# RWKV value projection and group norm: centring each head's values before the recurrence in place of centring its output

A Trainium2 kernel in Tile, reviewed for correctness before it was run.

## The reference

~~~python
import math
import jax, jax.numpy as jnp
from jax import lax
import numpy as np
D_MODEL = 1024
BATCH = 1
SEQ = 1024
DEPTH = 2
N_MIXERS = 2
N_RWKV_LAYERS = (DEPTH + N_MIXERS - 1) // N_MIXERS
N_DIFF_LAYERS = DEPTH // N_MIXERS
NORM_EPS = 1e-6
RW_HEAD = 64
RW_HEADS = D_MODEL // RW_HEAD
RW_WIDTH = RW_HEADS * RW_HEAD
RW_N_PROJ = 4
RW_N_MIX = 6
DECAY_LORA = max(32, int(round(1.8 * D_MODEL ** 0.5 / 32)) * 32)
ICLR_LORA = max(32, int(round(1.8 * D_MODEL ** 0.5 / 32)) * 32)
GN_EPS = 64e-5
DA_HEADS = 8
DA_QK_DIM = D_MODEL // DA_HEADS // 2
DA_V_DIM = 2 * DA_QK_DIM
DA_WIDTH = DA_HEADS * DA_V_DIM
DA_SUBLN_EPS = 1e-5
ROPE_THETA = 10000.0
Q_BLOCK = 128
PLE_DIM = 256
kernel_name = 'rwkv7_diffattn_interleaved_trunk'
def rms_norm(x, g, eps=NORM_EPS):
    xf = x.astype(jnp.float32)
    y = xf * lax.rsqrt(jnp.mean(xf * xf, axis=-1, keepdims=True) + eps)
    return (y * g.astype(jnp.float32)).astype(x.dtype)
def token_shift(x):
    return jnp.pad(x, ((0, 0), (1, 0), (0, 0)))[:, :-1]
def rwkv7_mixer(h, mu, w_in, w0, w1, w2, a0, a1, a2, k_k, k_a, r_k, ln_w, ln_b, w_out):
    B, S, _ = h.shape
    H, N = RW_HEADS, RW_HEAD
    f32 = jnp.float32
    dx = token_shift(h) - h
    xm = h[:, :, None, :] + dx[:, :, None, :] * mu[:RW_N_PROJ]
    proj = jnp.einsum('bsgd,dgc->bsgc', xm, w_in.reshape(D_MODEL, RW_N_PROJ, RW_WIDTH))
    r, k, v, gate = proj[:, :, 0], proj[:, :, 1], proj[:, :, 2], proj[:, :, 3]
    xw = h + dx * mu[4]
    xa = h + dx * mu[5]
    w_log = -jax.nn.softplus(-(w0 + jnp.tanh(xw @ w1) @ w2).astype(f32)) - 0.5
    decay = jnp.exp(-jnp.exp(w_log))
    a = jax.nn.sigmoid((a0 + (xa @ a1) @ a2).astype(f32))
    kk = (k * k_k).reshape(B, S, H, N).astype(f32)
    kk = kk / jnp.maximum(jnp.sqrt(jnp.sum(kk * kk, axis=-1, keepdims=True)), 1e-12)
    k = k.astype(f32) * (1.0 + (a - 1.0) * k_a.astype(f32))
    def heads(t):
        return t.reshape(B, S, H, N).astype(f32)
    rh, kh, vh, wh, ah = heads(r), heads(k), heads(v), heads(decay), heads(a)
    bh = kk * ah
    def step(state, inp):
        r_t, w_t, k_t, v_t, kk_t, b_t = inp
        sa = jnp.einsum('bhij,bhj->bhi', state, kk_t)
        state = (state * w_t[:, :, None, :] - sa[..., None] * b_t[:, :, None, :]
                 + v_t[..., None] * k_t[:, :, None, :])
        y_t = jnp.einsum('bhij,bhj->bhi', state, r_t)
        return state, y_t
    seq_first = lambda t: jnp.swapaxes(t, 0, 1)
    s0 = jnp.zeros((B, H, N, N), f32)
    _, y = lax.scan(step, s0, (seq_first(rh), seq_first(wh), seq_first(kh),
                               seq_first(vh), seq_first(kk), seq_first(bh)))
    y = jnp.swapaxes(y, 0, 1)
    mean = jnp.mean(y, axis=-1, keepdims=True)
    var = jnp.mean(jnp.square(y - mean), axis=-1, keepdims=True)
    y = ((y - mean) * lax.rsqrt(var + GN_EPS) * ln_w.reshape(H, N).astype(f32)
         + ln_b.reshape(H, N).astype(f32))
    bonus = jnp.sum(rh * kh * r_k.astype(f32), axis=-1, keepdims=True) * vh
    y = (y + bonus).reshape(B, S, RW_WIDTH).astype(h.dtype)
    return (y * jax.nn.silu(gate)) @ w_out
def rope(x, cos, sin):
    half = x.shape[-1] // 2
    x1, x2 = x[..., :half], x[..., half:]
    rot = jnp.concatenate([-x2, x1], axis=-1)
    return (x * cos + rot * sin).astype(x.dtype)
def diff_attn_mixer(h, w_in, lq1, lk1, lq2, lk2, subln, w_out, lambda_init):
    B, S, _ = h.shape
    H, dk, dv = DA_HEADS, DA_QK_DIM, DA_V_DIM
    f32 = jnp.float32
    nb = S // Q_BLOCK
    proj = h @ w_in
    q, k, v, gate = jnp.split(proj, [2 * H * dk, 4 * H * dk, 4 * H * dk + H * dv], axis=-1)
    q = q.reshape(B, S, H, 2, dk)
    k = k.reshape(B, S, H, 2, dk)
    v = v.reshape(B, S, H, dv)
    pos = jnp.arange(S, dtype=f32)
    inv_freq = 1.0 / (ROPE_THETA ** (jnp.arange(0, dk, 2, dtype=f32) / dk))
    ang = pos[:, None] * inv_freq[None, :]
    ang = jnp.concatenate([ang, ang], axis=-1)
    cos = jnp.cos(ang)[:, None, None, :]
    sin = jnp.sin(ang)[:, None, None, :]
    q = rope(q, cos, sin)
    k = rope(k, cos, sin)
    lam = (jnp.exp(jnp.sum(lq1.astype(f32) * lk1.astype(f32)))
           - jnp.exp(jnp.sum(lq2.astype(f32) * lk2.astype(f32))) + lambda_init)
    scale = dk ** -0.5
    qb = q.reshape(B, nb, Q_BLOCK, H, 2, dk).transpose(1, 0, 3, 4, 2, 5)
    kt = k.transpose(0, 2, 3, 1, 4)
    vt = v.transpose(0, 2, 1, 3)
    key_pos = jnp.arange(S)
    def block(args):
        i, qi = args
        s = jnp.einsum('bhcqd,bhckd->bhcqk', qi, kt).astype(f32) * scale
        q_pos = i * Q_BLOCK + jnp.arange(Q_BLOCK)
        s = jnp.where(key_pos[None, :] <= q_pos[:, None], s, -jnp.inf)
        pr = jax.nn.softmax(s, axis=-1)
        att = pr[:, :, 0] - lam * pr[:, :, 1]
        return jnp.einsum('bhqk,bhkd->bhqd', att.astype(vt.dtype), vt)
    o = lax.map(block, (jnp.arange(nb), qb))
    o = o.transpose(1, 0, 3, 2, 4).reshape(B, S, H, dv)
    o = rms_norm(o, subln, DA_SUBLN_EPS) * (1.0 - lambda_init)
    o = o.reshape(B, S, DA_WIDTH)
    return (o * jax.nn.silu(gate)) @ w_out
def setup_inputs(seed: int = 0) -> dict:
    key = jax.random.key(seed)
    ks = iter(jax.random.split(key, 40))
    nrm = lambda shape, s: jax.random.normal(next(ks), shape, jnp.float32) * s
    NA, NB, D, C = N_RWKV_LAYERS, N_DIFF_LAYERS, D_MODEL, RW_WIDTH
    lin = jnp.linspace(0.0, 1.0, C, dtype=jnp.float32)
    return {
        'x': nrm((BATCH, SEQ, D), 1.0),
        'p': nrm((DEPTH, BATCH, SEQ, PLE_DIM), 1.0),
        'rw_norm': 1.0 + nrm((NA, D), 0.05),
        'rw_mu': jax.random.uniform(next(ks), (NA, RW_N_MIX, D), jnp.float32),
        'rw_w_in': nrm((NA, D, RW_N_PROJ * C), D ** -0.5),
        'rw_w0': (-7.0 + 5.0 * lin ** 0.85 + 0.5)[None, :] + nrm((NA, C), 0.1),
        'rw_w1': nrm((NA, D, DECAY_LORA), D ** -0.5),
        'rw_w2': nrm((NA, DECAY_LORA, C), 0.1 * DECAY_LORA ** -0.5),
        'rw_a0': nrm((NA, C), 0.1),
        'rw_a1': nrm((NA, D, ICLR_LORA), D ** -0.5),
        'rw_a2': nrm((NA, ICLR_LORA, C), 0.3 * ICLR_LORA ** -0.5),
        'rw_k_k': 0.85 + nrm((NA, C), 0.05),
        'rw_k_a': 1.0 + nrm((NA, C), 0.05),
        'rw_r_k': nrm((NA, RW_HEADS, RW_HEAD), 0.1),
        'rw_ln_w': 1.0 + nrm((NA, C), 0.05),
        'rw_ln_b': nrm((NA, C), 0.02),
        'rw_w_out': nrm((NA, C, D), C ** -0.5),
        'da_norm': 1.0 + nrm((NB, D), 0.05),
        'da_w_in': nrm((NB, D, 4 * DA_HEADS * DA_QK_DIM + 2 * DA_WIDTH), D ** -0.5),
        'da_lq1': nrm((NB, DA_QK_DIM), 0.1),
        'da_lk1': nrm((NB, DA_QK_DIM), 0.1),
        'da_lq2': nrm((NB, DA_QK_DIM), 0.1),
        'da_lk2': nrm((NB, DA_QK_DIM), 0.1),
        'da_subln': 1.0 + nrm((NB, DA_V_DIM), 0.05),
        'da_w_out': nrm((NB, DA_WIDTH, D), DA_WIDTH ** -0.5),
        'pe_norm': 1.0 + nrm((DEPTH, D), 0.05),
        'pe_w_gate': nrm((DEPTH, D, D), D ** -0.5),
        'pe_w_proj': nrm((DEPTH, PLE_DIM, D), PLE_DIM ** -0.5),
        'final_norm': 1.0 + nrm((D,), 0.05),
    }
def reference(x, p, rw_norm, rw_mu, rw_w_in, rw_w0, rw_w1, rw_w2, rw_a0, rw_a1, rw_a2,
              rw_k_k, rw_k_a, rw_r_k, rw_ln_w, rw_ln_b, rw_w_out,
              da_norm, da_w_in, da_lq1, da_lk1, da_lq2, da_lk2, da_subln, da_w_out,
              pe_norm, pe_w_gate, pe_w_proj, final_norm):
    h = x
    for i in range(DEPTH):
        j = i // N_MIXERS
        if i % N_MIXERS == 0:
            h = h + rwkv7_mixer(rms_norm(h, rw_norm[j]), rw_mu[j], rw_w_in[j], rw_w0[j], rw_w1[j],
                                rw_w2[j], rw_a0[j], rw_a1[j], rw_a2[j], rw_k_k[j], rw_k_a[j],
                                rw_r_k[j], rw_ln_w[j], rw_ln_b[j], rw_w_out[j])
        else:
            lambda_init = 0.8 - 0.6 * math.exp(-0.3 * i)
            h = h + diff_attn_mixer(rms_norm(h, da_norm[j]), da_w_in[j], da_lq1[j], da_lk1[j],
                                    da_lq2[j], da_lk2[j], da_subln[j], da_w_out[j], lambda_init)
        g = jax.nn.sigmoid(rms_norm(h, pe_norm[i]) @ pe_w_gate[i])
        h = h + g * (p[i] @ pe_w_proj[i])
    return rms_norm(h, final_norm)
_drawn_inputs = setup_inputs
def setup_inputs(seed=0):
    import zlib
    import numpy as np
    out = dict(_drawn_inputs(seed))
    spreads = {}
    factors = {'rw_w1': 8.0,
     'rw_w2': 8.0,
     'rw_a0': 3.151,
     'rw_k_k': 3.187,
     'rw_ln_w': 2.747,
     'rw_ln_b': 5.623,
     'da_lq1': 8.0,
     'da_lk1': 8.0,
     'da_lq2': 6.653,
     'da_lk2': 8.0,
     'da_subln': 3.692,
     'pe_norm': 4.604}
    for name, (base, spread) in spreads.items():
        noise = np.random.default_rng([zlib.crc32(name.encode()), seed]).standard_normal(out[name].shape)
        drawn = base * np.exp(spread * noise) if base else spread * noise
        out[name] = __import__('jax').numpy.asarray(drawn.astype(out[name].dtype))
    for name, factor in factors.items():
        out[name] = (out[name] * factor).astype(out[name].dtype)
    return out
~~~

## The kernel before

This version passed the check below.

Parts that the change does not touch are left out, as marked.

~~~python
import math
from contextlib import ExitStack
import numpy as np
import concourse.bass as bass
import concourse.tile as tile
from concourse import mybir
from concourse.masks import make_identity
from concourse._compat import with_exitstack
F32 = mybir.dt.float32
F32R = mybir.dt.float32r
BF16 = mybir.dt.bfloat16
I32 = mybir.dt.int32
AF = mybir.ActivationFunctionType
ALU = mybir.AluOpType
AX = mybir.AxisListType
PSUM = bass.MemoryType.PSUM
DRAM = bass.MemoryType.DRAM
P = 128
D = 1024
SEQ = 1024
KT = D // P
NT = SEQ // P
L = 64
NCH = SEQ // L
LI = 0.8 - 0.6 * math.exp(-0.3)
NEG = -1.0e30
VEC = ["rw_norm", "mu0", "mu1", "mu2", "mu3", "mu4", "mu5", "a0", "k_k", "k_a", "r_k",
       "ln_b", "pe0", "pe1", "da_norm"]
NVEC = len(VEC)
@with_exitstack
def trunk(ctx: ExitStack, tc: tile.TileContext, A, out):
    nc = tc.nc
    V, S, G, T = nc.vector, nc.scalar, nc.gpsimd, nc.tensor
    cp = ctx.enter_context(tc.tile_pool(name="const", bufs=1, reuse_waits="tile"))
    dp = ctx.enter_context(tc.tile_pool(name="scratch", bufs=1, space=DRAM))
    ident = cp.tile([P, P], F32, name="ident")
    make_identity(nc, ident)
    vecs = cp.tile([P, NVEC, KT], F32, name="vecs")
    nc.sync.dma_start(out=vecs, in_=A["vecs"])
    vec = {n: vecs[:, i] for i, n in enumerate(VEC)}
    pp_d = [dp.tile([SEQ, D], F32, name=f"pp_d{i}") for i in range(2)]
    kb_d = dp.tile([KT, P, NCH, 2, L], F32, name="kb_d")
    kkr_d = dp.tile([KT, P, NCH, 2, L], F32, name="kkr_d")
    v_d = dp.tile([SEQ, D], F32, name="v_d")
    sg_d = dp.tile([KT, P, SEQ], F32, name="sg_d")
# ... lines 46 to 56 left out
    def split(hi, lo, src, lo_eng=None):
        S.activation(hi, src, AF.Copy)
        (lo_eng or G).tensor_tensor(out=lo, in0=src, in1=hi.bitcast(F32), op=ALU.subtract)
    def mm3(ps, ah, al, bh, bl, start, stop):
# ... lines 61 to 63 left out
    def turns(ms):
        for a, b in zip(ms, ms[1:]):
            tc.add_manual_dep(b.ins, a.ins.name,
# ... lines 67 to 69 left out
    def copy_alt(o, i):
        alt[0] ^= 1
        if alt[0]:
            S.copy(o, i)
        else:
            V.tensor_copy(out=o, in_=i)
    plast = cp.tile([P, KT, NCH], F32, name="plast")
    ssn = cp.tile([P, NT, 16], F32, name="ssn")
    rn = cp.tile([P, NCH, 2, 4], F32, name="rn")
    bon = cp.tile([P, NT, 16], F32, name="bon")
    HC = NCH // 2
    NX = 3
    GR = ((0,), (1,), (2, 3), (4, 5), (6, 7))
    XB = 16
    NB = lambda nm, **k: tc.tile_pool(name=nm, bufs=1, reuse_waits="tile", **k)
    NP = lambda nm: tc.tile_pool(name=nm, bufs=1, space=PSUM, reuse_waits="tile")
# ... lines 86 to 95 left out
    def ple_half(pp, ly, i, hf, ops, mk, mb=4):
        ph, wh = ops
        ts_, hs = slice(i * P, (i + 1) * P), slice(hf * 512, hf * 512 + 512)
        ps = pp.tile([P, 512], F32, tag="mm", name=f"pps{ly}{i}{hf}", bufs=mb)
# ... lines 100 to 107 left out
    NU = 4
    early, co_l, ps1 = {}, {}, []
    units = {}
    def stage1(st, c):
        j0 = 4 * st
        u = f"{st}_{c}"
        kkr = early["co"].tile([P, 4, P], F32, tag="kkr", name="kkr" + u, bufs=NU)
        kb = early["co"].tile([P, 4, P], F32, tag="kb", name="kb" + u, bufs=2)
        oc = slice((1 - st) * L, (1 - st) * L + L)
        m = (co_l if c % 2 else early)["co"].tile([P, 2, 4, P], F32, tag=f"m{c % 2}", name="m" + u, bufs=2)
        kbn = early["co"].tile([P, 4, P], F32, tag="kbn", name="kbn" + u, bufs=NU)
# ... lines 119 to 124 left out
        def bonus():
            pr = early["co"].tile([P, 4, L], F32, tag="prod", name="pr" + u, bufs=1)
            G.tensor_tensor(out=pr, in0=kkr[:, :, oc], in1=kb[:, :, oc], op=ALU.mult)
            G.tensor_tensor(out=pr, in0=pr, in1=vec["r_k"][:, j0:j0 + 4].unsqueeze(2).to_broadcast([P, 4, L]),
                            op=ALU.mult)
            pt = ps1[0].tile([P, 2, P], F32, tag=ps1[1], name="prt" + u, bufs=2)
# ... lines 131 to 134 left out
            for b in range(2):
                V.tensor_reduce(out=bo[:, :, b], in_=pt[64 * b:64 * b + 64].rearrange("p a (h l) -> p a h l", h=2),
                                axis=AX.X, op=ALU.add)
        def turn():
            kbp = early["co"].tile([P, 4, P], F32, tag="kbp", name="kbp" + u, bufs=1)
            G.tensor_tensor(out=kbp, in0=kb, in1=plast[:, j0:j0 + 4, c:c + 1].to_broadcast([P, 4, P]),
                            op=ALU.mult)
            pt = ps1[0].tile([P, 4, P], F32, tag=ps1[1], name="kbt" + u, bufs=2)
            for p_ in range(4):
                T.transpose(pt[:, p_], kbp[:, p_], ident)
            S.copy(kbn, pt)
        def mh():
            pm = [ps1[0].tile([P, 4, P], F32, tag=ps1[1], name=f"pm{h}{u}", bufs=2) for h in range(2)]
# ... lines 148 to 153 left out
            for h in range(2):
                V.tensor_tensor(out=m[:, h], in0=pm[h],
                                in1=early["mmask"][:, st:st + 1].to_broadcast([P, 4, P]), op=ALU.mult)
        return [(load, 0), (turn, 430), (mh, 850), (bonus, 430)]
    with NB("ab") as ab, NP("psab") as pp:
        hT = ab.tile([P, KT, SEQ + 1], F32, name="hT")
        G.memset(hT[:, :, 0:1], 0.0)
        cA = ab.tile([P, 6, KT], F32, name="cA")
        cB = ab.tile([P, 6, KT], F32, name="cB")
# ... lines 163 to 165 left out
        ha0 = ab.tile([P, KT], F32, name="ha0")
        G.tensor_scalar(out=ha0, in0=vec["a0"], scalar1=0.5, scalar2=None, op0=ALU.mult)
        hka = ab.tile([P, KT], F32, name="hka")
        G.tensor_scalar(out=hka, in0=vec["k_a"], scalar1=0.5, scalar2=None, op0=ALU.mult)
        hka1 = ab.tile([P, KT], F32, name="hka1")
        G.tensor_scalar(out=hka1, in0=vec["k_a"], scalar1=-0.5, scalar2=1.0, op0=ALU.mult, op1=ALU.add)
        half = lambda hf: slice(hf * 512, hf * 512 + 512)
        def xslot(nm, n=512):
            return (ab.tile([P, 513], F32R, tag="xmh", name=nm + "h", bufs=XB)[:, 0:n],
                    ab.tile([P, 513], F32R, tag="xml", name=nm + "l", bufs=XB)[:, 0:n])
        def wraw(nm):
            return ab.tile([P, D], F32, tag="wr", name=nm, bufs=2)
        def wpair(nm):
            return (ab.tile([P, D], F32R, tag="wh", name=nm + "h", bufs=3),
                    ab.tile([P, D], F32R, tag="wl", name=nm + "l", bufs=3))
        def make_xm(g, kt, hf):
            h, lo = xslot(f"xm{g}_{kt}_{hf}")
            t = ab.tile([P, 512], F32, tag="xmt", name=f"xmt{g}_{kt}_{hf}", bufs=3)
# ... lines 184 to 186 left out
            else:
                S.activation(t, hc, AF.Copy, scale=cA[:, g, kt:kt + 1])
            V.scalar_tensor_tensor(out=t, in0=hT[:, kt, half(hf)], scalar=cB[:, g, kt:kt + 1], in1=t,
                                   op0=ALU.mult, op1=ALU.add)
# ... lines 191 to 200 left out
        def dense_T(g, src, xm, ev, nxt, tick=lambda: None):
            new = [None, None]
            for jp in range(KT // 2):
                w = [wload(f"w{g}_{2 * jp + q}", src[2 * jp + q].rearrange("p k c -> p (k c)")) for q in range(2)]
                for hf in range(2):
                    for q in range(2):
                        ps = pp.tile([P, 512], F32, tag="mm", name=f"d{g}{2 * jp + q}{hf}", bufs=4)
# ... lines 208 to 217 left out
        tri = ab.tile([P, P], F32, name="tri")
        with NB("pl") as pl:
            ss0 = pl.tile([P, NT], F32, name="ss0")
            ms0 = pl.tile([P, NT], F32, name="ms0")
            rs0 = pl.tile([P, NT], F32, name="rs0")
            t0 = pl.tile([P, NT], F32, name="t0")
            def xload(i):
                xt = pl.tile([P, D], F32, tag="x", name=f"x{i}", bufs=4)
                nc.sync.dma_start(out=xt, in_=A["x"][i * P:(i + 1) * P, :])
                return xt
            def xnorm(ts, xs):
                xn = []
                for i, xt in zip(ts, xs):
                    n = pl.tile([P, D], F32, tag="xn", name=f"xn{i}", bufs=3)
                    S.activation(n, xt, AF.Square, accum_out=ss0[:, i:i + 1])
                    xn.append(n)
                cs = slice(ts[0], ts[-1] + 1)
                mean_eps(ms0[:, cs], ss0[:, cs], D, 1e-6)
                rsqrt(rs0[:, cs], ms0[:, cs], t0[:, cs])
                for i, xt, n in zip(ts, xs, xn):
                    V.tensor_scalar(out=n, in0=xt, scalar1=rs0[:, i:i + 1], scalar2=None, op0=ALU.mult)
                    for hf in range(2):
                        ps = pp.tile([P, 4, P], F32, tag="tr", name=f"xtr{i}_{hf}", bufs=2)
# ... lines 241 to 250 left out
            pst = lambda nm: pl.tile([P, 512], F32, tag="ppo", name=nm, bufs=4)
            raws = ["wr", "wr", "wh", "wl"]
            def pmk(nm, dt):
                if dt is F32:
                    tag = raws.pop(0)
                    return ab.tile([P, D], F32, tag=tag, name=nm, bufs=2 if tag == "wr" else 3)
                return pl.tile([P, D], dt, name=nm)
# ... lines 258 to 268 left out
            for nm, cf in (("c", cA), ("p", cB)):
                t = wraw("lw" + nm).rearrange("p (k c) -> p k c", c=P)
                for g in range(2):
                    gs = slice(g * L, g * L + L)
                    V.tensor_tensor(out=t[:, :, gs], in0=wa[:, :, gs],
                                    in1=cf[:, 4 + g].unsqueeze(2).to_broadcast([P, KT, L]), op=ALU.mult)
                h, lo = wpair("lws" + nm)
                split(h, lo, t.rearrange("p k c -> p (k c)"))
# ... lines 277 to 280 left out
        with NB("cpool") as cpl:
            C = cpl.tile([P, KT, NCH, L + 1], F32, name="C")
            G.memset(C[:, :, :, 0:1], 0.0)
            hida = cpl.tile([P, SEQ], F32R, name="hida")
            a2h = cpl.tile([P, D], F32R, name="a2h")
            a2l = cpl.tile([P, D], F32R, name="a2l")
            with NB("lo") as lw:
                KW = L + 33
                hidw = lw.tile([P, SEQ], F32R, name="hidw")
                hid1 = lw.tile([KW, SEQ], F32R, name="hid1")
                w2h = lw.tile([P, D], F32R, name="w2h")
                w2l = lw.tile([KW, D], F32R, name="w2l")
                G.memset(hid1[L:KW].bitcast(F32), 1.0)
                G.memset(w2l[L:KW].bitcast(F32), 0.0)
                def sgt(nm):
                    return lw.tile([P, D], F32, tag="sg", name=nm, bufs=2)
                r = sgt("w2r")
                nc.sync.dma_start(out=r[0:L + 1], in_=A["w2"])
                for o in (0, L):
                    S.copy(w2h[o:o + L], r[0:L])
                V.tensor_tensor(out=w2l[0:L], in0=r[0:L], in1=w2h[0:L].bitcast(F32), op=ALU.subtract)
                S.copy(w2l[L:L + 1], r[L:L + 1])
                V.tensor_tensor(out=w2l[L + 32:KW], in0=r[L:L + 1], in1=w2l[L:L + 1].bitcast(F32), op=ALU.subtract)
                def lora(hf):
                    ps = pp.tile([P, 512], F32, tag="mm", name=f"hid{hf}", bufs=4)
# ... lines 306 to 313 left out
                    t = ab.tile([P, 512], F32, tag="xmt", name=f"hidt{hf}", bufs=3)
                    S.activation(t[0:L], ps[0:L], AF.Tanh)
                    hh = half(hf)
                    S.copy(hid1[0:L, hh], t[0:L])
                    S.copy(hidw[0:L, hh], t[0:L])
                    V.tensor_tensor(out=hidw[L:P, hh], in0=t[0:L], in1=hid1[0:L, hh].bitcast(F32), op=ALU.subtract)
                    S.copy(hida[L:P, hh], ps[L:P])
                    V.tensor_tensor(out=hida[0:L, hh], in0=ps[L:P], in1=hida[L:P, hh].bitcast(F32), op=ALU.subtract)
                    return early_xm
                def decay(i):
                    sg = sgt(f"dec{i}")
                    for hf in range(2):
                        ps = pp.tile([P, 512], F32, tag="aux", name=f"z{i}{hf}", bufs=2)
# ... lines 327 to 331 left out
                    for hf in range(2):
                        ps = pp.tile([P, 4, 2, L], F32, tag="tr", name=f"cs{i}{hf}", bufs=2)
# ... lines 334 to 339 left out
                def a2_parts():
                    r = sgt("a2r")
                    for o in (0, L):
                        nc.sync.dma_start(out=r[o:o + L], in_=A["a2"])
                    S.copy(a2h, r)
                    G.tensor_tensor(out=a2l[L:P], in0=r[L:P], in1=a2h[L:P].bitcast(F32), op=ALU.subtract)
                for hf in range(2):
# ... lines 347 to 354 left out
            with NB("kr") as a3:
                def tmp(nm):
                    return a3.tile([P, HC, L], F32, tag="tmp", name=nm, bufs=6)
                held = []
                def ev_k(j, hf, ps):
# ... lines 360 to 364 left out
                    pa = pp.tile([P, 512], F32, tag="aux", name=f"a{j}{hf}", bufs=2)
# ... lines 366 to 378 left out
                    kk = tmp(f"kk{j}{hf}")
                    S.activation(kk, ps3, AF.Copy, scale=vec["k_k"][:, jj])
                    V.tensor_scalar(out=a, in0=a, scalar1=-0.5, scalar2=-0.5, op0=ALU.mult, op1=ALU.add)
                    kb = a3.tile([P, HC, 2, L], F32, tag="kb", name=f"kb{j}{hf}", bufs=2)
# ... lines 383 to 391 left out
                def ev_k2():
# ... lines 393 to 395 left out
                    pt = pp.tile([P, 8, L], F32, tag="tr", name=f"kst{j}{hf}", bufs=2)
                    sf = sq.rearrange("p c l -> p (c l)")
                    for q in range(4):
                        T.transpose(pt[:, 2 * q:2 * q + 2].rearrange("p a b -> p (a b)"), sf[:, q * P:(q + 1) * P],
                                    ident)
                    V.tensor_reduce(out=ssn[:, hf * 4:hf * 4 + 4, 2 * j:2 * j + 2],
                                    in_=pt.rearrange("p (q h) l -> p q h l", h=2), axis=AX.X, op=ALU.add)
                def norms():
                    ev_k2()
                    V.tensor_scalar(out=ssn, in0=ssn, scalar1=1e-24, scalar2=None, op0=ALU.max)
                    V.reciprocal(ssn, ssn)
                    for st in range(2):
                        o = 64 * st
                        for par in range(2):
                            V.tensor_copy(
                                out=rn[o:o + 64].rearrange("p (t two) h j -> p two t j h", two=2)[:, par],
                                in_=ssn[par * 64:par * 64 + 64, :, st * 8:st * 8 + 8].rearrange(
                                    "p t (j h) -> p t j h", h=2))
                def ev_r(j, hf, ps):
# ... lines 415 to 423 left out
        tip_cm = tc.tile_pool(name="tip", bufs=1, reuse_waits="tile", side="right")
        tip = ctx.enter_context(tip_cm)
        tis = [tip.tile([P, 32, L], F32, tag=f"ti{q}", name=f"ti{q}") for q in range(4)]
        iv_cm = tc.tile_pool(name="iv", bufs=1, reuse_waits="tile", side="right")
        iv = iv_cm.__enter__()
        def inv4(tag, nm):
            return iv.tile([P, 32, 32], F32, tag=tag, name=nm, bufs=1)
# ... lines 431 to 433 left out
        def inv_pb(q):
            nq = iv.tile([P, 4, 2, 4, L], F32, tag="nq", name=f"nq{q}", bufs=1)
            nqs[q] = nq.rearrange("p c h j l -> p (c h j) l")
            for cc in range(4):
                c = 4 * q + cc
                bb = iv.tile([P, KT, L], F32, tag="bb", name=f"bb{c}", bufs=2)
                kk = iv.tile([P, KT, L], F32, tag="kk", name=f"kk{c}", bufs=2)
# ... lines 441 to 444 left out
                pb = [pp.tile([P, 4, L], F32, tag="aux", name=f"pb{c}{h}", bufs=2) for h in range(2)]
# ... lines 446 to 454 left out
                for h in range(2):
                    V.tensor_tensor(out=nq[:, cc, h], in0=pb[h],
                                    in1=rn[:, c, h].unsqueeze(2).to_broadcast([P, 4, L]), op=ALU.mult)
                    yield
        def inv_diag(q):
# ... lines 460 to 471 left out
            tm = iv.tile([P, 256], F32, tag="tm", name=f"tm{q}", bufs=1)
            if not ivt:
                ivt[:] = iv.tile([P, 16, 32], F32, name="prhs"), iv.tile([P, 16, L], F32, name="pairs")
                G.memset(ivt[1], 0.0)
            prhs, pairs = ivt
            for j in range(31):
                w, n = j + 1, 31 - j
                tv = tm[:, 0:n * w].rearrange("p (n w) -> p n w", w=w)
                V.tensor_tensor(out=tv, in0=tb[:, j:j + 1, 0:w].to_broadcast([P, n, w]),
                                in1=nb[:, j + 1:32, j:j + 1].to_broadcast([P, n, w]), op=ALU.mult)
                V.tensor_tensor(out=tb[:, j + 1:32, 0:w], in0=tb[:, j + 1:32, 0:w], in1=tv, op=ALU.add)
                if j % 4 == 3:
                    yield
                if j == 28:
                    for st in range(2):
                        o = 64 * st
                        for y in range(2):
                            S.copy(pairs[o + 32 * y:o + 32 * y + 32, :, 32 * y:32 * y + 32],
                                   nqf[o:o + 32, 16 * y:16 * y + 16, 32:64])
            ea = inv4("ea", f"ea{q}")
            V.transpose(ea.rearrange("p h s -> p s h"), tb.rearrange("p t s -> p s t"))
            for st in range(2):
                o = 64 * st
                for y in range(2):
                    S.copy(prhs[o + 32 * y:o + 32 * y + 32], ea[o:o + 32, 16 * y:16 * y + 16])
            V.transpose(ti[:, :, 0:32].rearrange("p h t -> p t h"), tb)
            for st in range(2):
                r = slice(64 * st + 32, 64 * st + 64)
                S.copy(ti[r, :, 32:64], ti[r, :, 0:32])
                G.memset(ti[r, :, 0:32], 0.0)
        def inv_merge(q):
# ... lines 503 to 506 left out
            def products(nm):
                pg = [pp.tile([P, 16, 32], F32, tag="tr", name=f"{nm}{q}{st}", bufs=2) for st in range(2)]
# ... lines 509 to 517 left out
            for st in range(2):
                o = 64 * st
                for y in range(2):
                    r, hs_ = slice(o + 32 * y, o + 32 * y + 32), slice(16 * y, 16 * y + 16)
                    S.copy(pairs[r, :, 32 * y:32 * y + 32], pg[st][r])
                    S.copy(prhs[r], ti[o + 32:o + 64, hs_, 32:64])
                yield
            for _ in range(Y2 + 1):
# ... lines 526 to 528 left out
            for st in range(2):
                o = 64 * st
                for y in range(2):
                    S.copy(ti[o:o + 32, 16 * y:16 * y + 16, 32:64], po[st][o + 32 * y:o + 32 * y + 32])
                yield
        def inv_steps():
# ... lines 535 to 549 left out
        TV, TG = 1.0, 2.0
# ... lines 551 to 555 left out
        def ev_g(j, hf, ps):
            e = ab.tile([P, 512], F32, tag="xmt", name=f"ge{j}{hf}", bufs=3)
# ... lines 558 to 562 left out
        for q in range(4):
            wv = [wload(f"wv{q}{k2}", A["wv"][q, k2].rearrange("p k c -> p (k c)")) for k2 in range(2)]
            for i in range(NT):
                x_ = xm[i // 4]
                ts_ = slice((i % 4) * P, (i % 4 + 1) * P)
                ps = pp.tile([P, 512], F32, tag="mm", name=f"v{q}{i}", bufs=4)[:, 0:256]
# ... lines 569 to 574 left out
                st = ab.tile([P, 512], F32, tag="xmt", name=f"vst{q}{i}", bufs=3)[:, 0:256]
                S.copy(st, ps)
                nc.sync.dma_start(out=v_d[i * P:(i + 1) * P, q * 256:(q + 1) * 256], in_=st)
# ... lines 578 to 583 left out
        def gtick():
# ... lines 585 to 587 left out
            elif npt[0] == 48:
                tick(1000)
                iv_cm.__exit__(None, None, None)
                cm = early["cm"] = tc.tile_pool(name="early", bufs=1, reuse_waits="tile", side="right")
                e = early["co"] = cm.__enter__()
                ps1[:] = [pp, "aux"]
                mk = early["mmask"] = e.tile([P, 2, P], F32, name="mmask")
# ... lines 595 to 603 left out
    def slot(nm):
        q = nslot[0] % RB
        nslot[0] += 1
        if q < 4:
            t = tip.tile([P, 2, D], F32R, tag=f"ti{q}", name=nm)
        else:
            t = de.tile([P, 2, D], F32R, tag="r", name=nm, bufs=RB - 4)
        return t[:, 0], t[:, 1]
    def wrow(nm, src, own=None, scale=None, lo_eng=None, raw=None, load=True):
        r = de.tile([P, D], F32, tag="raw", name=nm + "r", bufs=RAW) if raw is None else raw
# ... lines 614 to 621 left out
        elif lo_eng is not None:
            S.activation(r, r, AF.Copy, scale=scale)
            split(h, lo, r, lo_eng)
        else:
            S.activation(h, r, AF.Copy, scale=scale)
            V.scalar_tensor_tensor(out=lo, in0=r, scalar=scale, in1=h.bitcast(F32), op0=ALU.mult, op1=ALU.subtract)
        return h, lo
    def gate_row(ly, kt, own=None, eng=None, raw=None, load=True):
        return wrow(f"pwg{ly}{kt}", A["pwg"][ly, :, kt], own, vec[f"pe{ly}"][:, kt:kt + 1], eng, raw, load)
    def stats(pool, nm):
        return cp.tile([P, 1], F32, tag="st1", name=nm, bufs=10)
# ... lines 633 to 649 left out
    def transpose_split(pp, nm, src, hi, lo, scale=None, tag="tr"):
        for hf in range(2):
            ps = pp.tile([P, 4, P], F32, tag=tag, name=f"{nm}{hf}", bufs=2)
# ... lines 653 to 655 left out
            if scale is None:
                S.activation(h_, ps, AF.Copy)
                V.tensor_tensor(out=l_, in0=ps, in1=h_.bitcast(F32), op=ALU.subtract)
            else:
                S.activation(h_, ps, AF.Copy, scale=scale)
                V.scalar_tensor_tensor(out=l_, in0=ps, scalar=scale, in1=h_.bitcast(F32),
                                       op0=ALU.mult, op1=ALU.subtract)
    def proj_N(pp, nm, ah, al, w, tag="mm", bufs=4, by_row=False, parts=2, tick=lambda n: None):
        pss = [pp.tile([P, 512], F32, tag=tag, name=f"{nm}{hf}", bufs=bufs) for hf in range(2)]
        if parts == 3:
            t = pp.tile([P, 512], F32, tag="mm", name=f"{nm}2", bufs=2)
# ... lines 667 to 681 left out
    def ple_tail(mk, pool, nm, pss, h, pp_src):
# ... lines 683 to 686 left out
        for ps in pss:
# ... lines 688 to 692 left out
            V.scalar_tensor_tensor(out=h[:, cs], in0=th[:, cs], scalar=0.5, in1=h[:, cs], op0=ALU.mult, op1=ALU.add)
            S.activation(th[:, cs], h[:, cs], AF.Square, accum_out=sp[-1])
        return sp
    h2_d = dp.tile([SEQ, D], F32, name="h2_d")
    o_d = dp.tile([SEQ, D], F32, name="o_d")
    kview = lambda t: t.rearrange("p (k t) -> p k t", t=P)
    RB, RAW = 7, 2
    ss1 = cp.tile([P, NT], F32, name="ss1")
    h1_d = dp.tile([SEQ, D], F32, name="h1_d")
    dw = ctx.enter_context(NB("dw"))
    def big(kt, x, nm, dt=F32R):
        return dw.tile([P, D], dt, tag=f"b{kt}{x}", name=nm, bufs=1)
    with NB("d") as d, NP("psco") as pp:
# ... lines 706 to 711 left out
        for st in range(2):
            s_ = co.tile([P, 4, P], F32, name=f"state{st}")
            G.memset(s_, 0.0)
            state.append(s_)
        dt_ = lambda tag, nm, bufs=1, dt=F32: d.tile([P, D], dt, tag=tag, name=nm, bufs=bufs)
        ctx_c = {}
        vus = {}
        def vload(c):
            vu = co.tile([P, 2, 4, 2, L], F32, tag="vu", name=f"vu{c}", bufs=2)
            for st in range(2):
                nc.sync.dma_start(out=vu[64 - 64 * st:128 - 64 * st, st].rearrange("p j h l -> p (j h l)"),
                                  in_=v_d[c * L:(c + 1) * L, st * 512:st * 512 + 512])
            vus[c] = vu
        half_ = lambda x: slice(64 * x, 64 * x + 64)
        def chain_x(c):
# ... lines 727 to 730 left out
            for st in range(2):
                kkr, kbn, m = units[st, c]
                vu = vu2[:, st]
                px_.append(pp.tile([P, 4, 2, L], F32, tag="xy", name=f"xy{st}_{c}", bufs=2))
# ... lines 735 to 748 left out
            x = co.tile([P, 4, 2, L], F32, tag="x", name=f"x{c}", bufs=1)
            for st in range(2):
                xs_, ys_, vu, px = ctx_c[st]
                spl = None
                if c < NCH - 1:
                    spl = co.tile([P, 4, L], F32, tag="spl", name=f"spl{st}_{c}", bufs=2)
                    for h in range(2):
                        hs = half_(h)
                        G.tensor_tensor(out=spl[hs], in0=state[st][hs, :, hs],
                                        in1=plast[hs, 4 * st:4 * st + 4, c:c + 1].to_broadcast([64, 4, L]),
                                        op=ALU.mult)
                S.copy(x[xs_], px[xs_])
                ctx_c[st] += (spl, x)
        def chain_u(c):
            ti = tis[c // 4]
            pu = [pp.tile([P, 4, 2, L], F32, tag="us", name=f"u{st}_{c}", bufs=2) for st in range(2)]
# ... lines 765 to 773 left out
            for st in range(2):
                xs_, vu = ctx_c[st][0], ctx_c[st][2]
                V.tensor_tensor(out=vu[xs_], in0=pu[st][xs_],
                                in1=rn[xs_, c].rearrange("p h j -> p j h").unsqueeze(3).to_broadcast([64, 4, 2, L]),
                                op=ALU.mult)
        def chain_s(c):
            ms = []
            if c < NCH - 1:
                for st in range(2):
                    vu, spl, kbn = ctx_c[st][2], ctx_c[st][4], units[st, c][1]
                    pS = pp.tile([P, 4, L], F32, tag="us", name=f"s{st}_{c}", bufs=2)
# ... lines 785 to 799 left out
            for st in range(2):
                ys_, px = ctx_c[st][1], ctx_c[st][3]
                units.pop((st, c))
                S.copy(D1[c // 2]["y"][po:po + 64, st * 512:st * 512 + 512], px[ys_].rearrange("p j h l -> p (j h l)"))
        D1, wo = {}, {}
        def wo_row(kt):
# ... lines 806 to 812 left out
        def d1_pieces(i):
# ... lines 814 to 816 left out
            def load():
                w["v"] = dt_("vn", f"vn{i}")
                nc.sync.dma_start(out=w["v"], in_=v_d[rows, :])
                w["sg"] = kview(dt_("sg", f"sg{i}"))
                nc.sync.dma_start(out=w["sg"], in_=sg_d[:, :, rows].rearrange("j p t -> p j t"))
                w["x"] = dt_("xr", f"xr{i}")
                nc.sync.dma_start(out=w["x"], in_=A["x"][rows, :])
            def norm():
                y3 = y.rearrange("p (h l) -> p h l", l=L)
                st = d.tile([P, 4, 16], F32, tag="gst", name=f"gst{i}", bufs=2)
                V.tensor_reduce(out=st[:, 0], in_=y3, axis=AX.X, op=ALU.add)
                V.tensor_scalar(out=st[:, 0], in0=st[:, 0], scalar1=-1.0 / L, scalar2=None, op0=ALU.mult)
                V.tensor_tensor(out=y3, in0=y3, in1=st[:, 0].unsqueeze(2).to_broadcast([P, 16, L]), op=ALU.add)
# ... lines 830 to 832 left out
            def norm2():
                st, sq, vn = w["st"], w["sq"], w["v"]
                y3 = y.rearrange("p (h l) -> p h l", l=L)
                V.tensor_reduce(out=st[:, 1], in_=sq.rearrange("p (h l) -> p h l", l=L), axis=AX.X, op=ALU.add)
                mean_eps(st[:, 1], st[:, 1], L, 64e-5)
                rsqrt(st[:, 2], st[:, 1], st[:, 3])
                V.tensor_tensor(out=y3, in0=y3, in1=st[:, 2].unsqueeze(2).to_broadcast([P, 16, L]), op=ALU.mult)
                G.tensor_tensor(out=y, in0=y, in1=lnw, op=ALU.mult)
                v3 = vn.rearrange("p (h l) -> p h l", l=L)
                G.tensor_tensor(out=v3, in0=v3, in1=bon[:, i].unsqueeze(2).to_broadcast([P, 16, L]), op=ALU.mult)
                V.tensor_tensor(out=y, in0=y, in1=vn, op=ALU.add)
                w["gh"] = kview(dt_("gh", f"gh{i}", 2, F32R))
                w["gl"] = kview(dt_("gl", f"gl{i}", 2, F32R))
                w["ps"] = [None, None]
            def turn(hf):
                yg, gh, gl = w["sg"], w["gh"], w["gl"]
                ps = pp.tile([P, 4, P], F32, tag="t", name=f"ytr{i}{hf}", bufs=2)
# ... lines 850 to 858 left out
            def mms(hf, k0):
                gh, gl = w["gh"], w["gl"]
                cs = slice(hf * 512, hf * 512 + 512)
                if k0 == 0:
                    w["ps"][hf] = pp.tile([P, 512], F32, tag="mm", name=f"op{i}{hf}", bufs=2)
# ... lines 864 to 866 left out
                if k0 + 2 == KT:
                    V.tensor_tensor(out=w["x"][:, cs], in0=w["ps"][hf], in1=w["x"][:, cs], op=ALU.add)
                    if hf == 1:
                        nc.sync.dma_start(out=h1_d[rows, :], in_=w["x"])
                        sq = dt_("sq", f"h1sq{i}")
                        S.activation(sq, w["x"], AF.Square, accum_out=ss1[:, i:i + 1])
            def mk(hf, k0):
                return lambda: mms(hf, k0)
# ... lines 875 to 892 left out
        lnw = dt_("lnw", "lnw")
        nc.sync.dma_start(out=lnw, in_=A["lnw"].to_broadcast([P, D]))
        def stp(nm):
            return co.tile([P, 512], F32, tag="pst", name=nm, bufs=2)
# ... lines 897 to 905 left out
        def early_raw():
            er.append(tip.tile([P, 2, D], F32, tag="ti2", name="pwg0raw"))
# ... lines 908 to 912 left out
        EG = (G, G)
        later[12].append((early_raw, 1))
        later[13] += [(early_row(q), 1) for q in range(2)]
        for c in range(NCH):
# ... lines 917 to 934 left out
            if c % 2:
                for x, pc in enumerate(d1_pieces(c // 2)):
                    if x == 1 and c == NCH - 3:
                        later[c + 2][:0] = pc
# ... lines 939 to 952 left out
        GE = (None, None, None, G, None, G, None, G)
        def gate_w():
            kt = len(wg)
            raw = d2.tile([P, D], F32, tag="graw", name=f"pwg0{kt}r", bufs=2) if kt % 4 > 1 else None
            own = None if kt < RB else tuple(d2.tile([P, D], F32R, name=f"wg7{x}") for x in "hl")
            wg.append(gate_row(0, kt, own, GE[kt], raw))
        D2, hT2, nring, RS = {}, [], [], [None]
        GS = (slice(0, 6), slice(6, 8))
        def pre2(i):
            h1 = d2.tile([P, D], F32, tag="h", name=f"h1b{i}", bufs=3)
# ... lines 963 to 992 left out
        def turn2(i, pp, tag, n2s, kps=range(KT // 2)):
            ts_ = slice((i - 1) * P, (i + 1) * P)
            for kp in kps:
                ps = pp.tile([P, 2, 2, P], F32, tag=tag, name=f"htr{i}{kp}", bufs=2)
# ... lines 997 to 1000 left out
                for k2 in range(2):
# ... lines 1002 to 1004 left out
                    h_, l_ = hT2[kt][0][:, ts_], hT2[kt][1][:, ts_]
                    S.activation(h_, pf, AF.Copy, scale=g)
                    V.scalar_tensor_tensor(out=l_, in0=pf, scalar=g, in1=h_.bitcast(F32),
                                           op0=ALU.mult, op1=ALU.subtract)
# ... lines 1009 to 1028 left out
        TT = (2, 4, 6, 8)
        n2p = {j: list(range(KT // 2)) for j in (1, 3, 5)}
        for i in range(1, NT):
# ... lines 1032 to 1040 left out
            if i == NT - 3:
                dw0 = [de.tile([P, D], F32, tag="raw", name=f"dw0{k4}r", bufs=RAW) for k4 in range(2)]
# ... lines 1043 to 1047 left out
    DH = 8
    with tc.tile_pool(name="at", bufs=1, reuse_waits="tile") as at, tc.tile_pool(name="psat", bufs=1, space=PSUM, reuse_waits="tile") as pp:
        rc = at.tile([P, NT, 32], F32, name="rc")
        nc.sync.dma_start(out=rc, in_=A["rcos"])
        rsn = at.tile([P, NT, 32], F32, name="rsn")
        nc.sync.dma_start(out=rsn, in_=A["rsin"])
        cm = at.tile([P, P], F32, name="cm")
        nc.sync.dma_start(out=cm, in_=A["causal"])
        q0 = [at.tile([P, 2, P], F32R, name=f"q0{x}") for x in range(2)]
        for x in range(2):
            G.memset(q0[x].bitcast(F32), 0.0)
        lamt = at.tile([P, 4, L], F32, tag="rp2", name="lamt", bufs=2)
        nc.sync.dma_start(out=lamt.rearrange("p a l -> p (a l)"), in_=A["lam"].to_broadcast([P, 4 * L]))
        lr = at.tile([P, 2], F32, name="lr")
        for q in range(2):
            V.tensor_tensor(out=lamt[:, 2 * q], in0=lamt[:, 2 * q], in1=lamt[:, 2 * q + 1], op=ALU.mult)
            V.tensor_reduce(out=lr[:, q:q + 1], in_=lamt[:, 2 * q], axis=AX.X, op=ALU.add)
        S.activation(lr, lr, AF.Exp)
        nlam = at.tile([P, 1], F32, name="nlam")
        V.tensor_tensor(out=nlam, in0=lr[:, 1:2], in1=lr[:, 0:1], op=ALU.subtract)
        V.tensor_scalar(out=nlam, in0=nlam, scalar1=-LI, scalar2=None, op0=ALU.add)
        H = {}
        q1 = at.tile([P, 2, SEQ], F32R, name="q1")
        sub = at.tile([P, 1], F32, name="sub")
        nc.sync.dma_start(out=sub, in_=A["subln"])
        def wload2(h, k4, lo_eng):
            r = de.tile([P, D], F32, tag="raw", name=f"dw{h}{k4}r", bufs=RAW)
# ... lines 1075 to 1078 left out
        def head(h):
            H[h] = dict(
                w=dw0 if h == 0 else [], rp={}, sg={}, ob={},
                k1=at.tile([P, 2, SEQ], F32R, tag="k1", name=f"k1_{h}", bufs=2),
                k2=at.tile([P, SEQ], F32R, tag="k2", name=f"k2_{h}", bufs=2),
                vh=at.tile([P, NT, P], F32, tag="vh", name=f"vh{h}", bufs=2),
                st=at.tile([P, 3, NT], F32, tag="ost", name=f"ost{h}", bufs=2))
        def pmm(h, i, part):
# ... lines 1087 to 1089 left out
            if part == 0:
                c["ps"] = pp.tile([P, 512], F32, tag="mm", name=f"qkv{h}{i}", bufs=2)
# ... lines 1092 to 1099 left out
            t1 = at.tile([P, 4, L], F32, tag="rp1", name=f"rp{h}{i}", bufs=3)
            t2 = at.tile([P, 4, L], F32, tag="rp2", name=f"rq{h}{i}", bufs=2)
            half = lambda t: t.rearrange("p a (b l) -> p a b l", b=2)
            co4 = rc[:, i].unsqueeze(1).unsqueeze(1).to_broadcast([P, 4, 2, 32])
            si4 = rsn[:, i].unsqueeze(1).unsqueeze(1).to_broadcast([P, 4, 2, 32])
            V.tensor_tensor(out=half(t1), in0=half(p3), in1=co4, op=ALU.mult)
            V.tensor_tensor(out=half(t2), in0=half(p3), in1=si4, op=ALU.mult)
            S.copy(c["vh"][:, i], ps[:, 256:384])
            sg = at.tile([P, P], F32, tag="sg", name=f"sg{h}{i}", bufs=12)
            S.activation(sg, ps[:, 384:512], AF.Tanh, scale=0.5)
# ... lines 1110 to 1114 left out
        def qkt(h, i):
            c = H[h]
            pt = pp.tile([P, 2, 2, P], F32, tag="tr", name=f"qkt{h}{i}", bufs=2)
# ... lines 1118 to 1124 left out
            for m in range(2):
                me, ot = slice(64 * m, 64 * m + 64), slice(64 - 64 * m, 128 - 64 * m)
                S.activation(k1[me, m, ts_], pf[me, 1], AF.Copy)
                S.activation(q1[me, m, ts_], pf[me, 0], AF.Copy, scale=-0.125)
                G.tensor_copy(out=k1[ot, m, ts_], in_=k1[me, m, ts_].bitcast(F32))
                V.scalar_tensor_tensor(out=q1[ot, m, ts_], in0=pf[me, 0], scalar=-0.125,
# ... lines 1131 to 1137 left out
        def scores(h, i):
# ... lines 1139 to 1143 left out
            l_ = at.tile([P, 2], F32, tag="l", name=f"l{h}{i}", bufs=4)
# ... lines 1145 to 1148 left out
            for m in range(2):
                ps = pp.tile([P, SEQ], F32, tag="sc", name=f"sc{h}{i}{m}", bufs=2)
# ... lines 1151 to 1154 left out
                mx = at.tile([P, 1], F32, tag="mx", name=f"mx{h}{i}{m}", bufs=4)
                seed = 3.0e38
                if i:
                    seed = at.tile([P, 1], F32, tag="mxs", name=f"mxs{h}{i}{m}", bufs=4)
                    V.tensor_reduce(out=seed, in_=ps[:, 0:n - P], axis=AX.X, op=ALU.min)
                V.tensor_tensor_reduce(out=ps[:, n - P:n], in0=ps[:, n - P:n], in1=cm, scale=1.0, scalar=seed,
                                       op0=ALU.add, op1=ALU.min, accum_out=mx)
                e = at.tile([P, SEQ], F32, tag="e", name=f"e{h}{i}{m}", bufs=3)
                S.activation(e[:, 0:n], ps[:, 0:n], AF.Exp, scale=-1.0, bias=mx, accum_out=l_[:, m:m + 1])
                es.append(e)
            c[i] = (es, l_)
        def combine(h, i):
# ... lines 1167 to 1169 left out
            r = at.tile([P, 2], F32, tag="r2", name=f"r{h}{i}", bufs=4)
# ... lines 1171 to 1176 left out
        def values(h, i):
# ... lines 1178 to 1180 left out
            for k0 in range(0, i + 1, 4):
                k1 = min(k0 + 4, i + 1)
                pt = pp.tile([P, 4, P], F32, tag="tr", name=f"at{h}{i}{k0}", bufs=2)
                for kb in range(k0, k1):
                    T.transpose(pt[:, kb - k0], e[:, kb * P:(kb + 1) * P], ident)
                a_ = at.tile([P, 4, P], F32, tag="aT", name=f"aT{h}{i}{k0}", bufs=2)
                V.tensor_copy(out=a_[:, 0:k1 - k0], in_=pt[:, 0:k1 - k0])
                aT.append(a_)
            po = pp.tile([P, P], F32, tag="mm", name=f"av{h}{i}", bufs=2)
            for kb in range(i + 1):
                T.matmul(po, lhsT=aT[kb // 4][:, kb % 4], rhs=c["vh"][:, kb], start=(kb == 0), stop=(kb == i))
            ob = at.tile([P, P], F32, tag="ob", name=f"o{h}{i}", bufs=8)
            S.activation(ob, po, AF.Copy, scale=r[:, 0:1])
            c["ob"][i] = ob
            sq = at.tile([P, P], BF16, tag="osq", name=f"os{h}{i}", bufs=1)
# ... lines 1196 to 1215 left out
        def eturn(i):
# ... lines 1217 to 1221 left out
            for k0, k1 in ((0, 4), (4, 7)):
                ps = pp.tile([P, 4, P], F32, tag="tr", name=f"otr{i}{k0}", bufs=2)
# ... lines 1224 to 1230 left out
        def emm(i, hf):
            gh, gl = EE[i]
            cs = slice(hf * 512, hf * 512 + 512)
            ps = pp.tile([P, 512], F32, tag="mm", name=f"do{i}{hf}", bufs=2)
# ... lines 1235 to 1237 left out
        def turn7(i):
            ob = H[DH - 1]["o7"][i]
            pt = pp.tile([P, P], F32, tag="tr", name=f"o7{i}", bufs=2)
            T.transpose(pt, ob, ident)
            g7 = at.tile([P, 2, P], F32R, tag="rp1", name=f"g7{i}", bufs=3)
# ... lines 1243 to 1246 left out
        def emm7(i):
            g7 = G7[i]
            for hf in range(2):
                cs = slice(hf * 512, hf * 512 + 512)
                ps = pp.tile([P, 512], F32, tag="sc" if i > 2 and hf else "mm", name=f"do7{i}{hf}", bufs=2)
                mm3(ps, g7[:, 0], g7[:, 1], wo[7][0][:, cs], wo[7][1][:, cs], True, True)
                V.tensor_tensor(out=h3[i][:, cs], in0=ps, in1=h3[i][:, cs], op=ALU.add)
            sq = at.tile([P, SEQ], F32, tag="e", name=f"h3sq{i}", bufs=3)
            S.activation(sq, h3[i], AF.Square, accum_out=ss1[:, i:i + 1])
        wg1 = []
        def gate_pair(kt, tags, eng=G):
            own = None
            if tags == "k1":
                t = at.tile([P, 2, SEQ], F32R, tag="k1", name=f"wg1{kt}", bufs=2)
                own = (t[:, 0], t[:, 1])
            elif tags == "kv":
                own = (at.tile([P, SEQ], F32R, tag="k2", name=f"wg1{kt}h", bufs=2),
                       at.tile([P, SEQ], F32R, tag="vh", name=f"wg1{kt}l", bufs=2))
# ... lines 1265 to 1334 left out
        fin = at.tile([P, D], F32, tag="e", name="fin", bufs=3)
        nc.sync.dma_start(out=fin, in_=A["fnorm"].to_broadcast([P, D]))
        nf = [0]
        def mk(tag, nm):
            if tag == "sq":
                return at.tile([P, D], F32, tag="e", name=nm, bufs=3)
# ... lines 1341 to 1426 left out
def kernel(**inputs):
# ... lines 1428 to 1431 left out
    for name, a in _arrays(inputs).items():
        arrays[f"in_{name}"] = a
        args[name] = nc.dram_tensor(f"in_{name}", a.shape, mybir.dt.from_np(a.dtype), kind="ExternalInput").ap()
    o = nc.dram_tensor("out_0", (SEQ, D), F32, kind="ExternalOutput").ap()
# ... lines 1436 to 1440 left out
~~~

## The change

The group norm after the recurrence subtracts each head's mean over its 64 value channels. The recurrence is linear in v and never mixes value channels, so centring v per head beforehand gives an output that is already centred. The change takes head sums with the ScalarE accumulator while v is evacuated from PSUM, centres v on GpSimd and stores a second DRAM copy, `vc_d`, for the chain. The bonus term keeps the raw `v_d`, and three VectorE passes leave the `norm` step of the D1 phase.

~~~diff
--- before.py
+++ after.py
@@ -41,8 +41,9 @@
     pp_d = [dp.tile([SEQ, D], F32, name=f"pp_d{i}") for i in range(2)]
     kb_d = dp.tile([KT, P, NCH, 2, L], F32, name="kb_d")
     kkr_d = dp.tile([KT, P, NCH, 2, L], F32, name="kkr_d")
     v_d = dp.tile([SEQ, D], F32, name="v_d")
+    vc_d = dp.tile([SEQ, D], F32, name="vc_d")
     sg_d = dp.tile([KT, P, SEQ], F32, name="sg_d")
     def rsqrt(y, a, t):
         V.tensor_scalar(out=y.bitcast(I32), in0=a.bitcast(I32), scalar1=1, scalar2=None,
                         op0=ALU.arith_shift_right)
@@ -571,11 +572,17 @@
                         tick(TV)
                     cs = slice((kt % 4) * 256, (kt % 4) * 256 + 256)
                     mm3(ps, x_[kt][0][:, ts_], x_[kt][1][:, ts_], wv[kt // 4][0][:, cs], wv[kt // 4][1][:, cs],
                         kt == 0, kt == KT - 1)
-                st = ab.tile([P, 512], F32, tag="xmt", name=f"vst{q}{i}", bufs=3)[:, 0:256]
-                S.copy(st, ps)
-                nc.sync.dma_start(out=v_d[i * P:(i + 1) * P, q * 256:(q + 1) * 256], in_=st)
+                vt = ab.tile([P, 2, 4, L], F32, tag="xmt", name=f"vst{q}{i}", bufs=3)
+                sm = ssn[:, i, 4 * q:4 * q + 4]
+                for h in range(4):
+                    S.activation(vt[:, 0, h], ps[:, h * L:(h + 1) * L], AF.Copy, accum_out=sm[:, h:h + 1])
+                G.tensor_scalar(out=sm, in0=sm, scalar1=-1.0 / L, scalar2=None, op0=ALU.mult)
+                G.tensor_tensor(out=vt[:, 1], in0=vt[:, 0], in1=sm.unsqueeze(2).to_broadcast([P, 4, L]), op=ALU.add)
+                for x, dst in enumerate((v_d, vc_d)):
+                    nc.sync.dma_start(out=dst[i * P:(i + 1) * P, q * 256:(q + 1) * 256],
+                                      in_=vt[:, x].rearrange("p h l -> p (h l)"))
                 if q or i > 2:
                     tick(TV)
                 if q == 3 and i % 4 == 3:
                     new[i // 4] = make_half(3, i // 4)
@@ -719,9 +726,9 @@
         def vload(c):
             vu = co.tile([P, 2, 4, 2, L], F32, tag="vu", name=f"vu{c}", bufs=2)
             for st in range(2):
                 nc.sync.dma_start(out=vu[64 - 64 * st:128 - 64 * st, st].rearrange("p j h l -> p (j h l)"),
-                                  in_=v_d[c * L:(c + 1) * L, st * 512:st * 512 + 512])
+                                  in_=vc_d[c * L:(c + 1) * L, st * 512:st * 512 + 512])
             vus[c] = vu
         half_ = lambda x: slice(64 * x, 64 * x + 64)
         def chain_x(c):
             px_, ms = [], []
@@ -821,13 +828,9 @@
                 nc.sync.dma_start(out=w["sg"], in_=sg_d[:, :, rows].rearrange("j p t -> p j t"))
                 w["x"] = dt_("xr", f"xr{i}")
                 nc.sync.dma_start(out=w["x"], in_=A["x"][rows, :])
             def norm():
-                y3 = y.rearrange("p (h l) -> p h l", l=L)
                 st = d.tile([P, 4, 16], F32, tag="gst", name=f"gst{i}", bufs=2)
-                V.tensor_reduce(out=st[:, 0], in_=y3, axis=AX.X, op=ALU.add)
-                V.tensor_scalar(out=st[:, 0], in0=st[:, 0], scalar1=-1.0 / L, scalar2=None, op0=ALU.mult)
-                V.tensor_tensor(out=y3, in0=y3, in1=st[:, 0].unsqueeze(2).to_broadcast([P, 16, L]), op=ALU.add)
                 sq = dt_("sq", f"ysq{i}")
                 S.activation(sq, y, AF.Square)
                 w["st"], w["sq"] = st, sq
             def norm2():
~~~

## The check

The check is the build for the chip, then a run in the instruction-level simulator with its race detector on. The run must end, and the outputs must be finite and agree with the reference within bounds. The ways it can end:

A. it passes
B. a data race: two accesses to the same memory (SBUF, PSUM or DRAM) that nothing orders, a PSUM bank conflict among them
C. a semaphore race: a wait that different increments can meet, or an increment or clear that is not ordered with a wait and can change what the wait sees
D. deadlock or hang: instructions wait on each other for ever, whether the build finds the cycle, the simulator stops, or the run times out
E. NaN or inf turns up in an output or on the way
F. wrong values: finite, but they differ from the reference by more than the check allows
G. a read of memory that was never written or still holds another tile's data, or an access out of bounds
H. the build refuses the kernel: no space, an operand or instruction that the hardware rules do not allow, or a check of the builder such as low-precision accumulation
I. the chip stops the program with an error

## The review, before the run

**Algebra, the largest risk.** In the reference, state row i receives `v_t[i] * k_t`, a column-wise decay, and `-sa[i] * b_t`, where `sa[i]` is that row against `kk_t`. The mean over i obeys the same recurrence, driven by mean(v). Centred v and a zero start (`G.memset(s_, 0.0)`) give mean(y) = 0, so the new y equals the old y minus its mean.

The chunked form keeps this property. In `vu`, `px`, `pu` and `state`, `l` is a free axis, and the scales `rn` and `plast` do not depend on the value channel. The variance step in `norm2` is unchanged.

The bonus needs raw v. `d1_pieces.load` still reads `v_d[rows, :]`, and only `vload` moves to `vc_d`.

**Head layout.** Columns `q*256 + h*64 + l` hold head `4q+h`. `norm2` views `vn` as `"p (h l)"`, and `vload` fills `"p j h l"` from contiguous columns. Sums over `ps[:, h * L:(h + 1) * L]` are therefore per-head sums.

**ssn reused as scratch.** This place deserves the least trust. `ssn` holds the squared kk norms until `norms()` takes their reciprocals and copies them into `rn`. `norms` calls `ev_k2`, which works on tiles of the `kr` pool. That pool closes before `tip_cm` and the v loop, so `norms` should be traced first.

`inv_pb`, stepped inside the v loop, reads `rn` and not `ssn`. Tile orders the ScalarE overwrite behind the VectorE copies. Indices `[:, i, 4q:4q+4]` cover 8 × 16 distinct columns once each. A later read of `ssn` in unshown code is the remaining doubt; the visible code has none.

**Accumulator.** `accum_out` overwrites: `ss0`, `ss1` and `l_` are used the same way with no visible clearing. Each of the four Copy activations names its own `[P,1]` column. An accumulating read of PSUM already exists in the Exp of `scores`. Copy with `accum_out` is new here, but the skill's page "ScalarE: Activation LUTs" gives the accumulator as a general output of ACTIVATE.

**vt tile.** `[P, 2, 4, L]` is 512 fp32, exactly the `xmt` slot. ScalarE writes all of `vt[:, 0]` in four pieces, and GpSimd writes all of `vt[:, 1]`, so neither DMA reads unwritten bytes. The readers follow immediately in code, so three buffers make no slot cycle. Tile holds the slot until both DMAs finish.

**GpSimd.** Its operands `vt` and `ssn` are in SBUF; it never touches `ps`. The in-place `tensor_scalar` followed by the broadcast add is a same-engine dependence that Tile sees. The broadcast to `[P, 4, L]` matches `vt[:, 1]`.

**DRAM.** `vc_d` is a separate tile in `dp` and does not share memory with `v_d`. Its writes cover all rows over i and all columns over q, and Tile tracks its read dependence as it did for `v_d`.

**norm().** `y3` is removed there, but `norm2` defines its own. `st[:, 0]` is never written now and never read; `norm2` writes columns 1 to 3. `gst` gets its first write in `norm2`, still with two buffers and no changed consumer. Square now follows the ScalarE copies into y directly, and Tile orders them.

**Loop names.** `h`, `x` and `dst` become function-level loop names in the v loop. The loop's own indices are `q`, `i` and `kt`, so none is overwritten. The visible helper functions bind their own `h`.

**Numerics.** The leftover mean is fp32 rounding, of the order of y's own error, and 64e-5 guards small variances. Removing the mean before the chain adds no cancellation.

**Space.** No new SBUF or PSUM; 4 MiB more DRAM.

Chances: A 0.89, B 0.02, C 0.01, D 0.02, E 0.01, F 0.02, G 0.01, H 0.02, I 0.00.

Forecast: A

## The result

The version passed the check. It also gave the right result on a Trainium2 chip.

## Which parts matter

Each of these was run through the same check:

- the change without its part at lines 575 to 577 (from `st = ab.tile([P, 512], F32, tag="xmt", name=f"vst{q}{i}", bufs=3)[:, 0`) of the kernel before: produced NaN or inf ("NonfiniteError: vc_d_72 has 32768 nan elements, 100%")
- the change without its part at lines 723 to 723 (from `in_=v_d[c * L:(c + 1) * L, st * 512:st * 512 + 512])`) of the kernel before: gave wrong values ("output 0 (1, 1024, 1024): relative error 1.507e-01 (under 2e-2 is asked for); farthest at (0, 497, 814): 0.33559900522232056 for 1.3322300910949707")

## Why

The change holds because the recurrence treats each value channel alike. In the reference, row i of `state` gets `w_t[:, :, None, :]`, `b_t` and `k_t` factors that do not depend on i, and its own `sa` and `v_t` entry. The mean over i therefore obeys the same recurrence, driven by the mean of v. With centred v and the zero start `G.memset(s_, 0.0)`, y comes out centred, and the three VectorE passes in `norm` have nothing left to remove.

The run with line 723 left as before decides the chain's part. `vload` then read raw `v_d`, and `norm` no longer subtracted a mean. The `norm2` reduction, a mean of squares about zero, then took the head mean into the variance. The result had relative error 1.507e-01 against 2e-2. So the centring matters on these inputs, and the check sees its absence.

The run without lines 575 to 577 decides the producer. It reported "vc_d_72 has 32768 nan elements, 100%". One read in `vload` covers `c * L:(c + 1) * L` by 512 columns, which is 64 × 512 = 32768 elements. No other code filled `vc_d`. In the full change, 4 trips of q and 8 of i write 128 × 256 blocks, and 32 × 32768 elements is the whole of `SEQ` × `D`.

**Two copies.** The reference forms the bonus with `* vh`, the raw values. `d1_pieces` still has `nc.sync.dma_start(out=w["v"], in_=v_d[rows, :])`. Pointing that load at `vc_d` as well would lose the mean from the bonus, so the values would differ from the reference (not run; whether by more than the check allows is not shown).

**Head sums.** Each activation takes `ps[:, h * L:(h + 1) * L]` and its own column `sm[:, h:h + 1]`. A single sum over all 256 columns would mix four heads. The factor `-1.0 / L` followed by an add is a subtraction; a lost minus sign would double the mean (not run).

**Reuse of `ssn`.** It held the reciprocals of the squared norms that `norms` copies into `rn`, and `chain_u` reads `rn`, not `ssn`. A call of `norms` placed after the v loop would have read negated head means in their place. The call is in lines left out; the pass shows that no harm came of the reuse. The pass does not show that `accum_out` replaces the column: the old contents were reciprocals of sums of 64 squares, and by estimate, added in, they would have moved a mean by about 1e-4 or less, which the check would not see.

**Engines and slots.** ScalarE reads `ps`, while GpSimd sees only `vt` and `sm`, both in SBUF. PSUM has no path to GpSimd, so taking `ps` as the add's input would be refused. `vt` is 2 × 4 × 64 = 512 floats, the size of the other `xmt` tiles, and both halves are fully written before the two DMAs. Tile derives the waits from these accesses, and the race detector found nothing.

**`norm`.** `norm2` defines its own `y3` and writes `st[:, 1]` to `st[:, 3]` before reading them. `st[:, 0]` is now neither written nor read.

Not settled: whether the change is faster. It removes three VectorE passes for each D1 tile, but replaces 32 ScalarE copies by 128 shorter activations and doubles the value stores. No timing is shown. Keeping the old passes in `norm` beside the new centring was not run either.

## On a chip

The run on a Trainium2 chip gave the right result, so the gap a simulator pass would leave over the ScalarE accumulator reading PSUM is closed for these inputs. The two GpSimd steps need no ordering between cores: the Trainium skill's page "GPSIMD Engine Reference" gives each core its own 16 partitions, and both steps stay within a partition. Speed on the chip rests on nothing shown.

## The review in hindsight

The forecast of A was right. The deciding step was the algebra: "The mean over i obeys the same recurrence, driven by mean(v)", checked against the zero state and against scales that do not vary over the value channel. The run that fed the chain raw values confirms that this centring carries the group norm.

The second useful step was to follow both consumers of v separately: the chain on `vc_d`, the bonus on `v_d`. The review named the reuse of `ssn` as the least trusted place and left a doubt about readers in unshown code; the pass removes it.

One argument was thin. That `accum_out` overwrites was inferred from other uses with no visible clearing. An addition would be harder to see here than there, because `ssn` already held small finite numbers. The version before supports the inference: unless a line left out clears `ss0`, an accumulator added onto never-written `ss0` would have read memory that was never written, and that version passed.

## What to carry to other kernels

When a normalisation step is moved across a linear operation, check that every factor of the operation is independent of the axis being averaged and that the starting state is zero, then list every consumer of the tensor that was altered. A consumer that needs the raw values must still get them, here from its own copy `v_d`; feeding the chain the wrong one of the two copies gave a relative error of 0.15. When an old statistics tile is used again as scratch, find its last reader in code order and check that the new write replaces the old contents.
